# A change to a kernel

A Trainium2 kernel in raw Bass. Each change is traced through the code before it is run; then its result is given, and at the end why.

## The inputs

From the reference program:

~~~python
D_MODEL = 1024
BATCH = 1
SEQ = 256
DEPTH = 1
CHUNK = 64
Q_BLOCK = 128
HEAD_DIM = 64
D_MIX = D_MODEL
SB_HEADS = 8
SB_WIDTH = SB_HEADS * HEAD_DIM
RW_WIDTH = D_MIX - SB_WIDTH
RW_HEADS = RW_WIDTH // HEAD_DIM
DECAY_LORA = 64
AAA_LORA = 64
GATE_LORA = 128
RW_PROJ = 3 * RW_WIDTH + DECAY_LORA + AAA_LORA + GATE_LORA
PROJ_WIDTH = 3 * SB_WIDTH + RW_PROJ
D_FF = 2816
FFN_HALF = 0.5
RMS_EPS = 1e-6
LNX_EPS = 64e-5
GRID_W = 64
CTX_LEN = 256
EPS = 1e-6
N_HEADS = 8
HEAD_DIM_2 = D_MODEL // 16
QK_W = N_HEADS * 2 * HEAD_DIM_2
V_W = N_HEADS * 2 * HEAD_DIM_2
ATTN_SCALE = HEAD_DIM_2 ** -0.5
ROT_FREQS = HEAD_DIM_2 // 4
ROPE_BASE = 10000.0
LAMBDA_STD = 0.1
F_GROUPS = 4
F_GROUP_DIM = D_MODEL // 8
F_W = F_GROUPS * F_GROUP_DIM
Q_OFF = 0
K_OFF = Q_OFF + QK_W
V_OFF = K_OFF + QK_W
F_OFF = V_OFF + V_W
GA_OFF = F_OFF + F_W
GF_OFF = GA_OFF + D_MODEL
PROJ_W = GF_OFF + D_MODEL
N_GROUPS = 4
EXPERTS_PER_GROUP = 4
N_EXPERTS = N_GROUPS * EXPERTS_PER_GROUP
def setup_inputs(seed=0):
    out = dict(first_inputs(seed))
    for name, value in second_inputs(seed + 1).items():
        if name != "x":
            out[name + "_2"] = value
    return out
def setup_inputs(seed=0):
    import zlib
    import numpy as np
    out = dict(_drawn_inputs(seed))
    spreads = {}
    factors = {'sb_q_norm': 3.624,
     'sb_k_norm': 3.914,
     'rw_w2': 5.597,
     'rw_a0': 3.681,
     'rw_k_k': 4.615,
     'rw_k_a': 3.308,
     'rw_ln_w': 3.91,
     'rw_ln_b': 8.0,
     'norm_ffn2': 3.319,
     'b_mod_2': 3.524,
     'norm1_g_2': 8.0,
     'norm2_g_2': 6.545,
     'lam_q1_2': 64.0,
     'lam_k1_2': 64.0,
     'lam_q2_2': 5.192,
     'lam_k2_2': 4.702,
     'subln_g_2': 8.0,
     'b_router_group_2': 8.0,
     'b_router_expert_2': 8.0,
     'final_g_2': 8.106}
    for name, (base, spread) in spreads.items():
        noise = np.random.default_rng([zlib.crc32(name.encode()), seed]).standard_normal(out[name].shape)
        drawn = base * np.exp(spread * noise) if base else spread * noise
        out[name] = __import__('jax').numpy.asarray(drawn.astype(out[name].dtype))
    for name, factor in factors.items():
        out[name] = (out[name] * factor).astype(out[name].dtype)
    return out
~~~

## The kernel

This version passes the check below. Parts that the changes do not touch are left out, as marked.

~~~python
from contextlib import ExitStack
import numpy as np
import concourse.bass as bass
from concourse import mybir
P = 128
F32 = mybir.dt.float32
F32R = mybir.dt.float32r
U32 = mybir.dt.uint32
ACT = mybir.ActivationFunctionType
ALU = mybir.AluOpType
AX_X = mybir.AxisListType.X
T = 256
TT = T // P
D = 1024
KT = D // P
# ... lines 16 to 18 left out
CH = 64
NCH = T // CH
E = 16
# ... lines 22 to 27 left out
SLOT = 2048
RING = 6
HI_RING = 3
# ... lines 31 to 109 left out
def build(nc, a, out):
    ctx = ExitStack()
    with ctx:
# ... lines 113 to 151 left out
        def S(name):
            group = base.get(name, (name, 0))[0]
            if group not in sems:
                sems[group] = ctx.enter_context(nc.semaphore(group))
            return sems[group]
        def W(name, n):
            before = base.get(name, (name, 0))[1]
            return S(name), n + before if before else n
        def sb(name, shape):
            return ctx.enter_context(nc.sbuf_tensor(name, shape, F32))
        def with_r(name, shape):
            whole = sb(name, shape)
            offset = nc.sbuf_base - 4 * int(np.prod(shape[1:]))
            return whole, nc.alloc_sbuf_tensor_at(name + "_r", shape, F32R, offset=offset)
        ring, ring_r = with_r("ring", [P, RING * SLOT])
# ... lines 167 to 169 left out
        hall, hall_r = with_r("hall", [P, 2, KT, T])
        gb = sb("gb", [P, 2, D])
        arena, arena_r = with_r("arena", [P, 27 * 1024])
        modc = sb("modc", [P, 48])
        small = sb("small", [P, 72])
        ps = ctx.enter_context(nc.psum_tensor("ps", [P, 8, 512], F32))
# ... lines 176 to 178 left out
        def V(name, i=0):
            at, _ = VEC_AT[name]
            return vec[:, at + i:at + i + 1]
        def A(blk, n=1024, off=0):
            return arena[:, blk * 1024 + off:blk * 1024 + off + n]
# ... lines 184 to 188 left out
        def slot(n):
            return ring[:, (n % RING) * SLOT:(n % RING + 1) * SLOT]
        def cols(n):
# ... lines 192 to 197 stand in the diff
            return AR(blocks[n % HI_RING], SLOT)
        def lo(n):
            return ring_r[:, (n % RING) * SLOT:(n % RING + 1) * SLOT]
        def n_split(n):
            return n if n < N_WIN else n - (N_FFN2 - N_WIN)
        def hi_cols(n):
            return hi(n).rearrange("p (k n) -> p k n", k=KT)
        def lo_cols(n):
            return lo(n).rearrange("p (k n) -> p k n", k=KT)
# ... lines 207 to 216 left out
        tag_of_norm = {"f1": "n1", "f2": "n3"}
        norm_after = {"n2": "x1_done", "n3": "x2_done", "n4": "x3_done", "n5": "x4_done"}
        N_FFN1 = 0
        N_WIN = N_FFN1 + 3 * FFC
        N_WOUT = N_WIN + 13
        N_FFN2 = N_WOUT + 4
        N_WIN2 = N_FFN2 + 3 * FFC
# ... lines 224 to 227 left out
        N_EXP = N_O2 + 4
# ... lines 229 to 234 left out
        def ffn_chunks(i):
            use = [n_gate(i), n_up(i)] + ([n_down(i - 1)] if i else [])
            return [n for n in use if n + HI_RING < 3 * FFC]
# ... lines 238 to 240 left out
        wmod, wmod_2 = ([A(j, 2048).rearrange("p (k n) -> p k n", k=KT) for j in js] for js in ((0, 2), (4, 6)))
        mod_acc, mod_acc_2, ctx_acc = A(4, 4096), A(8, 2048), A(10, 2048)
        mod_prod = [A(2, 2048).rearrange("p (k n) -> p k n", k=KT)] * 2
        sg = A(19).rearrange("p (b n) -> p b n", b=2)
# ... lines 245 to 251 stand in the diff
        ubuf = A(4, 1028).rearrange("p (b f n) -> p b f n", b=2, f=2)
        ushift = A(4, 512, 1028).rearrange("p (f n) -> p f n", f=2)
# ... lines 254 to 260 left out
        ab_t, rb_t, ak_t, rk_t = (A(j).rearrange("p (i n) -> p i n", n=CH) for j in (6, 7, 8, 9))
# ... lines 262 to 267 left out
        inv_t, inv_tt, inv_x = (A(j).rearrange("p (i n) -> p i n", n=CH) for j in (23, 11, 15))
        level_a = [A(j).rearrange("p (i n) -> p i n", n=CH) for j in (20, 21)]
# ... lines 270 to 279 left out
        both_hi, both_lo = AR(23, 4096).rearrange("p (c k n) -> p c k n", c=2, k=KT), hall_r
# ... lines 281 to 293 left out
        heads_hi, heads_lo, y_mix_hi, y_mix_lo = (AR(j, 2048).rearrange("p (k n) -> p k n", k=8)
# ... lines 295 to 297 left out
        SLOTS = 64
        w_route, row_f = A(9, 160).rearrange("p (k n) -> p k n", k=KT), A(9, 1044, 160)[0:1, :]
        h_sel = A(0).rearrange("p (k n) -> p k n", k=KT)
# ... lines 301 to 313 left out
        w_gu = [a[k].rearrange("e (k p) n -> e p k n", p=P) for k in ("w_exp_gate_2", "w_exp_up_2")]
        w_dn = a["w_exp_down_2"].rearrange("e (k p) n -> e p k n", p=P)
# ... lines 316 to 320 left out
        def _(sp):
            def load(n, src, it=None, per=0):
                if n >= RING:
                    sp.wait_ge(*W("w_used", at(n - RING + 1, it, per)))
                view = slot(n).rearrange("p (k n) -> p k n", k=src.shape[1])
                sp.dma_start(view, src).then_inc(S(f"w_in_slot{n % RING}"), 16)
# ... lines 327 to 330 left out
            def ffn(n0, tag):
                def chunk(i, it=None):
                    load(n0 + n_gate(i), c256(tag + "_gate", at(i, it, 2)), it, 6)
                    load(n0 + n_up(i), c256(tag + "_up", at(i, it, 2)), it, 6)
                    if i >= 1:
                        load(n0 + n_down(i - 1), r256(tag + "_down", at(i - 1, it, 2)), it, 6)
                for i in range(FFN_PEEL):
                    chunk(i)
                with sp.Fori(0, FFN_LOOP) as it:
# ... lines 340 to 343 left out
                load(n0 + n_down(FFC - 1), r256(tag + "_down", FFC - 1))
            for t in range(TT):
                sp.dma_start(x[:, t, :], a["x"][t * P:(t + 1) * P, :]).then_inc(S(f"x_in{t}"), 16)
            ffn(N_FFN1, "ffn1")
            for j, c in enumerate([6 + c for c in RW_ORDER] + list(range(6))):
                load(N_WIN + j, c256("w_in", c))
            for c in range(4):
                load(N_WOUT + c, r256("w_out", c))
            ffn(N_FFN2, "ffn2")
            W2_ORDER = (4, 5, 6, 7, 0, 1, 2, 3) + tuple(range(8, 22))
            for j, c in enumerate(W2_ORDER):
                load(N_WIN2 + j, c256("w_in_2", c))
            for c in range(2):
                load(N_FO + c, w_four[:, :, c * 512:(c + 1) * 512])
            for c in range(4):
# ... lines 359 to 378 stand in the diff
            sp.wait_ge(*W("stored", 16 * 2))
        @block.gpsimd
        def _(pool):
            def modulate(tag, places, pairs, first, vectors):
                n = len(vectors)
                def load(b, col):
                    pool.dma_start(places[b], w_cols["w_mod_2"][:, :, bass.ds(col, 256)]).then_inc(
                        S(f"wmod_in{b}_{tag}"), 16)
                def chunk(b, it, done, load_next=True):
                    before = 2 * done + b
                    for i, (prod, o) in enumerate(vectors):
                        prod = prod[b]
                        pool.wait_ge(*W("mod_prod_" + tag, it * (2 * n) + (before * n + i + 1)))
                        pool.tensor_tensor(prod[:, 0:4, :], prod[:, 0:4, :], prod[:, 4:8, :], ALU.add).then_inc(
                            S("mod_half_" + tag), 1)
                        pool.wait_ge(*W("mod_half_" + tag, it * (4 * n) + (2 * (before * n + i) + 1)))
                        pool.tensor_tensor(prod[:, 0:2, :], prod[:, 0:2, :], prod[:, 2:4, :], ALU.add).then_inc(
                            S("mod_half_" + tag), 1)
                        pool.wait_ge(*W("mod_half_" + tag, it * (4 * n) + (2 * (before * n + i) + 2)))
                        pool.tensor_tensor(o[:, bass.ds(it * 512 + (done * 512 + b * 256), 256)], prod[:, 0, :],
                                           prod[:, 1, :], ALU.add).then_inc(S("mod_kept_" + tag), 1)
                    pool.wait_ge(*W("mod_kept_" + tag, it * (2 * n) + (before + 1) * n))
                    if load_next:
                        load(b, it * 512 + (first + 512 * (done + 1) + b * 256))
                load(0, first)
                load(1, first + 256)
                with pool.Fori(0, pairs - 1) as it:
# ... lines 406 to 411 left out
            pool.wait_ge(*W("w_used", N_FFN1 + 3 * FFC))
            pool.memset(r_scan, 1.0).then_inc(S("reset_ones"), 1)
            pool.wait_ge(*W("reset_ones", 1))
            pool.memset(r_scan.rearrange("p (c n) -> p c n", n=CH)[:, :, 0:1], 0.0).then_inc(S("reset_mask"), 1)
# ... lines 416 to 419 left out
            for m in (inv_t, inv_tt):
                pool.tensor_copy(m, C("eye_st").unsqueeze(1).broadcast_to([P, 16, CH])).then_inc(S("inv_init"), 1)
            pool.wait_ge(*W("sb_expo", 4))
            for level in range(6):
# ... lines 424 to 429 stand in the diff
                                           [P, 8, CH]), ALU.mult).then_inc(S("level_a"), 1)
            pool.wait_ge(*W("inv_x", 12))
            pool.memset(A(20, 2048), 0.0).then_inc(S("u_zero"), 1)
            pool.wait_ge(*W("w_used", N_FFN2))
# ... lines 434 to 439 left out
        def _(pe):
            def weight(n, it=None, per=0):
                pe.wait_ge(*W(f"w_in_slot{n % RING}", at(16 * (n // RING + 1), it, 16 * per // RING)))
            def split_weight(n, it=None, per=0):
                pe.wait_ge(*W("w_lo", at(n_split(n) + 1, it, per)))
            def mm(out_, lhsT, rhs, start=True, stop=True, group=False):
                return pe.matmul(out_, lhsT, rhs, start=start, stop=stop, skip_group_check=group)
            def norm_transposes(tag, b0=0, src=None):
                for t in range(TT):
                    pe.wait_ge(*W(tag + "_scaled", t + 1))
                    for k in range(KT):
                        m = pe.transpose(ps[:, b0 + k // 2, (k % 2) * T + t * P:(k % 2) * T + (t + 1) * P],
                                         (xn if src is None else src)[:, t, k * P:(k + 1) * P], ident)
                        if t == TT - 1 and k % 2:
                            m.then_inc(S(tag + "_turned"), 1)
            def normed(tag):
                pe.wait_ge(*W(tag + "_cols_v", 4))
                pe.wait_ge(*W(tag + "_cols_a", 4))
# ... lines 458 to 462 left out
            def ffn(n0, tag):
                def half(n, bank, it, first=False):
# ... lines 465 to 472 left out
                    m.then_inc(S("w_used"), 1)
                def down(i, it=None):
# ... lines 475 to 485 left out
                    m.then_inc(S("w_used"), 1)
# ... lines 487 to 508 left out
            def out_rows(n0, c):
                weight(n0 + c)
                for f, t in last_first(c == 3, range(2)):
                    lhs = mix[c // 2][:, 2 * (c % 2) + f, :]
                    for h in range(2):
                        m = mm(ps[:, 4 + 2 * t + h, :], lhs[:, t * P:(t + 1) * P],
                               rows(n0 + c)[:, f, h * 512:(h + 1) * 512],
# ... lines 516 to 518 left out
                m.then_inc(S("w_used"), 1)
# ... lines 520 to 524 left out
            norm_transposes("n1", 4)
            ffn(N_FFN1, "f1")
            pe.wait_ge(*W("mod_kept_1", 16))
            pe.wait_ge(*W("consts", 16))
            pe.wait_ge(*W("gate_rows", 32))
            pe.wait_ge(*W("f1_hidden", FFC))
            mod_columns(16, mod_acc[:, D:3 * D]).then_inc(S("mod_sums"), 1)
            for g in range(2):
                for h in range(2):
                    bank = 1 + h if g == 0 else (3 if h == 0 else 0)
                    if bank == 0:
                        pe.wait_ge(*W("mod_cols", 1))
                    first = 3 * g * D + h * 512
                    mm(ps[:, bank, :], ones, mod_acc[:, first:first + 512], stop=False)
# ... lines 539 to 547 stand in the diff
                weight(n)
                if j >= 4:
                    pe.wait_ge(*W("win_copied", j - 3))
                for f in range(2):
                    for k in range(KT):
                        if token_major:
                            m = mm(ps[:, j % 4, f * 256:(f + 1) * 256], h_t[:, k, f * P:(f + 1) * P],
                                   cols(n)[:, k, :], start=k == 0, stop=k == KT - 1)
                        else:
                            m = mm(ps[:, j % 4, f * T:(f + 1) * T], cols(n)[:, k, f * P:(f + 1) * P], h_t[:, k, :],
                                   start=k == 0, stop=k == KT - 1)
                m.then_inc(S("w_used"), 1)
            lora_w, lora_a, lora_g = small_w["w2"], small_w["a2"], small_w["g2"]
            def four(b0, f, sem):
                for k in range(4):
                    m = f(ps[:, b0 + k // 2, (k % 2) * T:(k % 2 + 1) * T], k)
                    if k % 2:
                        m.then_inc(S(sem), 1)
# ... lines 566 to 589 left out
            def by_token(src, b0, sem):
                for t in range(TT):
                    for k in range(4):
                        m = pe.transpose(ps[:, b0 + t, k * P:(k + 1) * P], src[:, k, t * P:(t + 1) * P], ident)
                    m.then_inc(S(sem), 1)
# ... lines 595 to 612 left out
            def gram(src, t, b0, sem):
                for h in range(8):
# ... lines 615 to 618 left out
                    if h % 4 == 3:
                        m.then_inc(S(sem), 1)
# ... lines 621 to 672 left out
            def inv(level, t, what):
                for h in range(8):
                    i = 8 * t + h
                    w, r, bank = {"x": (level_a[level % 2], inv_t, t), "t": (inv_tt, inv_x, 2),
                                  "tt": (inv_x, inv_tt, 3)}[what]
                    for q in range(2):
                        half = slice(q * CH, (q + 1) * CH)
                        m = mm(ps[half, bank, h * CH:(h + 1) * CH], w[half, i, :], r[half, i, :])
                m.then_inc(S("inv_" + what), 1)
            for level in range(6):
                for t in range(TT):
                    pe.wait_ge(*W("level_a", 2 * level + t + 1))
                    if level == 0:
                        pe.wait_ge(*W("inv_init", 2))
                        pe.wait_ge(*W("sb_expo", 4))
# ... lines 688 to 703 stand in the diff
                rows_ = slice(base, base + CH)
                pe.wait_ge(*W("tt_added", 12))
                if c:
                    pe.wait_ge(*W("state", c))
                for h in range(8):
                    o = ps[rows_, 0, h * CH:(h + 1) * CH]
# ... lines 710 to 714 left out
                for h in range(8):
                    m = mm(ps[rows_, 1, h * CH:(h + 1) * CH], inv_tt[:, 8 * t + h, :],
# ... lines 717 to 752 left out
            def product(j, group, part=slice(0, 2)):
# ... lines 754 to 775 left out
                if part.stop == 2:
                    m.then_inc(S("w_used"), 1)
# ... lines 778 to 847 left out
            for c in range(2):
# ... lines 849 to 855 left out
                m.then_inc(S("w_used"), 1)
            for c in range(4):
# ... lines 858 to 866 left out
                m.then_inc(S("w_used"), 1)
            for c in range(4):
                n = N_O2 + c
                split_weight(n)
                pe.wait_ge(*W("y_mix_lo", c + 1))
# ... lines 872 to 879 left out
                m.then_inc(S("w_used"), 1)
            norm_transposes("n5", 4)
            normed("n5")
            pe.wait_ge(*W("route_in", 48))
            for t in range(TT):
                for k in range(KT):
# ... lines 886 to 890 left out
            before = C("causal")[:, 0:P]
            sel = rt(4).rearrange("p (t e) -> p t e", t=TT)
            mm(ps[:, 1, 0:16], before, sel[:, 0, :])
            mm(ps[:, 1, 16:32], before, sel[:, 1, :], stop=False)
# ... lines 895 to 902 left out
            def scatter(i, sem=None):
# ... lines 904 to 906 left out
                for t in range(TT):
                    for h in range(2):
                        m = mm(ps[:, 4 + 2 * t + h, :], pick_t[:, t, :], y_e[:, h * 512:(h + 1) * 512], start=False,
# ... lines 910 to 915 stand in the diff
                pe.wait_ge(*W("picked", i + 1))
                for k in range(KT):
# ... lines 918 to 923 left out
                pe.wait_ge(*W("h_sel_v", i * 4 + 4))
                pe.wait_ge(*W("h_sel_a", i * 4 + 4))
# ... lines 926 to 937 stand in the diff
                    m = pe.transpose(ps[:, 3, t * P:(t + 1) * P], pick_g[:, t, :], ident)
                m.then_inc(S("pick_turned"), 1)
# ... lines 940 to 942 left out
                m.then_inc(S("hs_turned"), 1)
                pe.wait_ge(*W("hs_t", i + 1))
# ... lines 945 to 957 stand in the diff
            for h in range(2):
                m = mm(ps[:, h, :], ones[0:1, :], row_f[:, h * 512:(h + 1) * 512])
            m.then_inc(S("final_gain"), 1)
        @block.scalar
        def _(act):
            def f(out_, in_, func, **kw):
                return act.activation(out_, in_, func, **kw)
            def norm(tag):
                for t in range(TT):
                    if tag == "n1":
                        act.wait_ge(*W(f"x_in{t}", 16))
                    else:
                        act.wait_ge(*W(norm_after[tag], 2 * (t + 1)))
                    f(xn[:, t, :], x[:, t, :], ACT.Square, accum_out=ssum[:, t:t + 1]).then_inc(S(tag + "_ss"), 1)
                    act.wait_ge(*W(tag + "_ss", t + 1))
                    f(rstd[:, t:t + 1], ssum[:, t:t + 1], ACT.Sqrt, scale=1.0 / D, bias=EPS_COL).then_inc(
                        S(tag + "_root"), 1)
            def norm_cols(tag, gain, shift=None, b0=0, c=1):
                for k in range(4, 8):
                    act.wait_ge(*W(tag + "_turned", k // 2 + 1))
                    f(hall[:, c, k, :], ps[:, b0 + k // 2, (k % 2) * T:(k % 2 + 1) * T], ACT.Identity,
                      scale=gain(k), bias=shift(k) if shift else 0.0).then_inc(S(tag + "_cols_a"), 1)
            def norm_cols_hi(tag, gain):
                for k in range(KT):
                    act.wait_ge(*W(tag + "_turned", k // 2 + 1))
                    f(h_hi[:, k, :], ps[:, 4 + k // 2, (k % 2) * T:(k % 2 + 1) * T], ACT.Copy,
# ... lines 984 to 990 stand in the diff
            act.dma_start(vec[:, :], a["vectors"]).then_inc(S("vec_in"), 16)
# ... lines 992 to 1004 stand in the diff
                    S("gate_rows"), 16)
            def ffn(n0, tag):
                def chunk(i, it=None):
                    act.wait_ge(*W("w_used", at(n0 + n_gate(i) + 1, it, 6)))
# ... lines 1009 to 1011 left out
                    for n in ffn_chunks(i):
                        split(n0 + n + HI_RING, it, 6)
                for i in range(FFN_PEEL):
                    chunk(i)
                with act.Fori(0, FFN_LOOP) as it:
                    chunk(FFN_PEEL, it)
                    chunk(FFN_PEEL + 1, it)
# ... lines 1019 to 1024 stand in the diff
                    act.wait_ge(*W("gates_summed", 2 * g + h + 1))
                    f(gb[:, g, h * 512:(h + 1) * 512], ps[:, bank, :], ACT.Copy).then_inc(S("gates_kept"), 1)
# ... lines 1027 to 1034 stand in the diff
                if j < 7:
                    if j >= 2:
                        act.wait_ge(*W("shifted", j - 1))
                    elif j == 0:
                        act.wait_ge(*W("ubuf_zero", 1))
                    o = ubuf[:, j % 2, :, 1:T + 1]
                elif j < 11:
# ... lines 1042 to 1050 left out
            for k in range(4):
                act.wait_ge(*W("lora_w", k // 2 + 1))
                f(sig_w[:, k, :], ps[:, 4 + k // 2, (k % 2) * T:(k % 2 + 1) * T], ACT.Sigmoid,
                  bias=V("rw_w0", k)).then_inc(S("sig_w"), 1)
            for k in range(4):
                act.wait_ge(*W("lora_a", k // 2 + 1))
                f(av[:, k, :], ps[:, 6 + k // 2, (k % 2) * T:(k % 2 + 1) * T], ACT.Sigmoid,
                  bias=V("rw_a0", k)).then_inc(S("sig_a"), 1)
# ... lines 1059 to 1065 left out
            f(w_end, w_in_.rearrange("p k (c n) -> p k c n", n=CH)[:, :, :, CH - 1], ACT.Copy).then_inc(
# ... lines 1067 to 1125 left out
                act.wait_ge(*W("sb_o", 2 * j + 2))
                f(sq[:, 2 * j:2 * j + 2, :], ps[:, 4 + j, :].rearrange("p (f n) -> p f n", f=2),
                  ACT.Square).then_inc(S("sbo_sq"), 1)
# ... lines 1129 to 1141 stand in the diff
                rows_ = slice((c % 2) * CH, (c % 2 + 1) * CH)
                act.wait_ge(*W("rec_rhs", c + 1))
                act.wait_ge(*W("u_zero", 1))
                f(rhs_z[rows_, c % 2, :], ps[rows_, 0, :], ACT.Copy).then_inc(S("rhs_kept"), 1)
                act.wait_ge(*W("rec_y", c + 1))
                f(y_rw[:, :, c * CH:(c + 1) * CH], ps[:, 2 + c % 2, 0:256].rearrange("p (k n) -> p k n", k=4),
# ... lines 1148 to 1155 left out
            for n in range(HI_RING):
                split(N_FFN2 + n)
            norm("n3")
            norm_cols_hi("n3", lambda k: V("norm_ffn2", k))
# ... lines 1160 to 1165 left out
            ffn(N_FFN2, "f2")
# ... lines 1167 to 1182 left out
            for j in range(22):
                act.wait_ge(*W("w_used", N_WIN2 + j + 1))
# ... lines 1185 to 1194 left out
                else:
                    o = f_t if j < 14 else ga if j < 18 else gf
                    first = 2 * ((j - 12) % 2 if j < 14 else (j - 14) % 4)
                    f(o[:, first:first + 2, :], halves(b0), ACT.Copy).then_inc(S("w2_copied"), 1)
# ... lines 1199 to 1236 left out
            act.dma_start(row_f, a["rows"][:, 0:1044]).then_inc(S("route_in"), 16)
# ... lines 1238 to 1279 left out
            n_r = act.value_load(n_rounds[0:1, 0:1].bitcast(U32), min_val=1, max_val=4)
            with act.Fori(0, n_r * (E // 2)) as i:
# ... lines 1282 to 1285 left out
                for e in range(2):
                    half = slice(e * SLOTS, (e + 1) * SLOTS)
                    act.wait_ge(*W("w_used", i * 12 + (N_EXP + 4 * e + 2)))
# ... lines 1289 to 1291 left out
                act.wait_ge(*W("w_used", i * 12 + (N_EXP + 12)))
# ... lines 1293 to 1300 left out
        def _(v):
# ... lines 1302 to 1307 left out
            def norm_rows(tag):
                for t in range(TT):
                    v.wait_ge(*W(tag + "_root", t + 1))
                    link(v.reciprocal(rstd[:, t:t + 1], rstd[:, t:t + 1]))
                    ts(xn[:, t, :], x[:, t, :], rstd[:, t:t + 1], None, ALU.mult).then_inc(
                        S(tag + "_scaled"), 1)
            def split(n, it=None, per=0):
                v.wait_ge(*W("w_hi", at(n_split(n) + 1, it, per)))
                tt(lo(n), slot(n), hi(n), ALU.subtract).then_inc(S("w_lo"), 1)
# ... lines 1317 to 1321 left out
            def norm_cols(tag, gain, shift=None, b0=0, c=1):
                for k in range(4):
                    v.wait_ge(*W(tag + "_turned", k // 2 + 1))
                    src = ps[:, b0 + k // 2, (k % 2) * T:(k % 2 + 1) * T]
                    o = hall[:, c, k, :]
                    if shift:
                        m = ts(o, src, gain(k), shift(k), ALU.mult, ALU.add)
                    else:
                        m = ts(o, src, gain(k), None, ALU.mult)
                    m.then_inc(S(tag + "_cols_v"), 1)
            def add_rows(tag, used, scale):
                tile_0_of = {"x1_done": 1, "x2_done": 2, "x3_done": 3}
                for t in range(TT):
                    v.wait_ge(*(W("w_used", used) if t else W("tile_0", tile_0_of[tag])))
                    for h in range(2):
                        s = slice(h * 512, (h + 1) * 512)
                        stt(x[:, t, s], ps[:, 4 + 2 * t + h, :], scale, x[:, t, s], ALU.mult, ALU.add).then_inc(
# ... lines 1339 to 1355 left out
            def ffn(n0, tag):
                def chunk(i, it=None):
                    ahead = [n0 + n + HI_RING for n in ffn_chunks(i)]
                    for n in ahead[:1]:
                        split(n, it, 6)
                    v.wait_ge(*W("w_used", at(n0 + n_up(i) + 1, it, 6)))
                    v.wait_ge(*W(tag + "_silu", at(i + 1, it, 2)))
                    if i >= 2:
                        v.wait_ge(*W("w_used", at(n0 + n_down(i - 2) + 1, it, 6)))
# ... lines 1365 to 1372 left out
                    for n in ahead[1:]:
                        split(n, it, 6)
# ... lines 1375 to 1378 left out
                with v.Fori(0, FFN_LOOP) as it:
                    chunk(FFN_PEEL, it)
                    chunk(FFN_PEEL + 1, it)
# ... lines 1382 to 1390 stand in the diff
            def mod_columns(pieces):
                for j, bias, gain in pieces:
                    at_b, g0 = VEC_AT["b_mod_2"][0] + bias, VEC_AT[gain][0]
                    c_ = modc[:, 16 * j + 8:16 * j + 16]
# ... lines 1395 to 1408 stand in the diff
                    v.wait_ge(*W("shifted", j))
                u = ubuf[:, j % 2, :, 1:T + 1]
                link(tt(ushift, ubuf[:, j % 2, :, 0:T], u, ALU.subtract))
                for f in range(2):
# ... lines 1413 to 1416 left out
                    m = stt(o, ushift[:, f, :], V("rw_mu", tile), u[:, f, :], ALU.mult, ALU.add)
# ... lines 1418 to 1422 left out
            v.tensor_tensor_scan(cum.rearrange("p k n -> p (k n)"), r_scan, sig_w.rearrange("p k n -> p (k n)"),
                                 0.0, ALU.mult, ALU.add).then_inc(S("cum"), 1)
# ... lines 1425 to 1428 left out
            for k in range(4):
                ts(kk[:, k, :], xk[:, k, :], V("rw_k_k", k), None, ALU.mult).then_inc(S("kk_raw"), 1)
            v.wait_ge(*W("sig_a", 4))
            for k in range(4):
                m = ts(kf[:, k, :], av[:, k, :], 1.0, V("rw_k_a", k), ALU.subtract, ALU.mult)
            link(m)
            link(stt(kf, kf, 1.0, xk, ALU.add, ALU.mult))
# ... lines 1436 to 1474 left out
            stt(kn, kn, V("sb_k_norm"), sb_sq_k, ALU.mult, ALU.mult).then_inc(S("kn"), 1)
            v.wait_ge(*W("w_end", 1))
            for sem, ab, rb, b0 in (("gram_b", ab_t, rb_t, 0), ("gram_k", ak_t, rk_t, 4)):
                for j in range(4):
                    v.wait_ge(*W(sem, j + 1))
                    src = ps[:, b0 + j, :].rearrange("p (i w n) -> p i w n", w=2, n=CH)
                    for w, o, mask in ((0, ab, "strict"), (1, rb, "incl")):
                        tt(o[:, 4 * j:4 * j + 4, :], src[:, :, w, :],
                           C(mask).unsqueeze(1).broadcast_to([P, 4, CH]), ALU.mult).then_inc(S(sem + "_masked"), 1)
            both = lambda name: C(name).unsqueeze(1).broadcast_to([P, 2, 384])
            def sb_softplus(p):
                g = p % 2
                v.wait_ge(*W("sb_ln", p + 1))
                link(stt(sb_sp[g], ps[:, 2 * g:2 * g + 2, 0:384], 0.0, sb_e[g], ALU.max, ALU.add))
                tt(sb_sp[g], sb_sp[g], both("causal"), ALU.mult).then_inc(S("sb_sp"), 1)
            def sb_exponent(p):
# ... lines 1491 to 1494 left out
                stt(sb_att[g], ps[:, 2 * g:2 * g + 2, 0:384], 0.0, both("causal_add"), ALU.min,
                    ALU.add).then_inc(S("sb_expo"), 1)
# ... lines 1497 to 1502 left out
            v.wait_ge(*W("sbo_root", 1))
            link(v.reciprocal(kn, kn))
# ... lines 1505 to 1519 stand in the diff
                rows_ = slice((c % 2) * CH, (c % 2 + 1) * CH)
                v.wait_ge(*W("rec_u", c + 1))
                v.wait_ge(*W("u_zero", 1))
                v.tensor_copy(u_z[rows_, c % 2, :], ps[rows_, 1, :]).then_inc(S("u_kept"), 1)
                if c < NCH - 1:
                    v.wait_ge(*W("rec_state", c + 1))
                    sums = ps[:, 4, 0:256].rearrange("p (k n) -> p k n", k=4)
                    if c:
                        v.wait_ge(*W("rec_y", c))
                        link(tt(state_sum, sums, state[:, c % 2, :, :], ALU.add))
# ... lines 1530 to 1536 left out
            for k in range(4):
                m = ts(bonus[:, k, :], bonus[:, k, :], V("rw_ln_b", k), None, ALU.add)
# ... lines 1539 to 1542 left out
            for k in range(4):
                m = stt(y_c[:, k, :], y_c[:, k, :], V("rw_ln_w", k), g_rw[:, k, :], ALU.mult, ALU.mult)
# ... lines 1545 to 1548 left out
            tt(mix[1], y_n, bonus, ALU.add).then_inc(S("rw_out"), 1)
# ... lines 1550 to 1568 left out
            ts(small[:, 44:45], V("subln_g_2"), 1.0 - LAM_INIT, None, ALU.mult).then_inc(S("head_gain"), 1)
# ... lines 1570 to 1582 left out
            for j in range(8):
# ... lines 1584 to 1591 left out
                if j < 4:
                    tt(k_all[:, 2 * j:2 * j + 2, T:2 * T], rope_raw[g], rope_sh[g], ALU.add).then_inc(
# ... lines 1594 to 1612 left out
            def combine(n):
# ... lines 1614 to 1623 left out
                stt(o, probs[n % 4][:, 1, :], s_[:, 1:2], o, ALU.mult, ALU.add).then_inc(S("att_a"), 1)
# ... lines 1625 to 1661 left out
            for c in range(2):
                v.wait_ge(*W("w_used", N_FO + c + 1))
# ... lines 1664 to 1667 left out
            for c in range(4):
# ... lines 1669 to 1671 left out
                v.wait_ge(*W("w_used", N_AO + c + 1))
                link(tt(ga[:, s2, :], ga[:, s2, :], ps[:, 4 + c, :].rearrange("p (f n) -> p f n", f=2), ALU.mult))
                tt(y_mix[:, s2, :], y_mix[:, s2, :], ga[:, s2, :], ALU.add).then_inc(S("y_mix"), 1)
                split(N_O2 + c)
                v.wait_ge(*W("y_mix_hi", c + 1))
                tt(y_mix_lo[:, s2, :], y_mix[:, s2, :], y_mix_hi[:, s2, :], ALU.subtract).then_inc(
                    S("y_mix_lo"), 1)
            def add_gated(tag, gate, b0, used=None):
                for t in range(TT):
                    v.wait_ge(*(W("moe_sum", t + 1) if used is None else W("w_used", used) if t else
                                W("tile_0", 4)))
                    for h in range(2):
                        s = slice(h * 512, (h + 1) * 512)
                        link(tt(gated[:, t, s], ps[:, b0 + 2 * t + h, :], gb[:, gate, s], ALU.mult))
                        tt(x[:, t, s], x[:, t, s], gated[:, t, s], ALU.add).then_inc(S(tag), 1)
# ... lines 1687 to 1720 left out
            tt(rt(4), rt(13), rt(16), ALU.add).then_inc(S("chosen"), 1)
# ... lines 1722 to 1736 left out
            for r in range(4):
                tab = lambda m: m[:, 32 * r:32 * r + 32].rearrange("p (e t) -> p e t", t=TT)
                ts(tab(pos_tab), turned(rt(20)), -float(SLOTS * r), None, ALU.add).then_inc(S("tables"), 1)
# ... lines 1740 to 1763 left out
            n_r = v.value_load(n_rounds[0:1, 0:1].bitcast(U32), min_val=1, max_val=4)
            with v.Fori(0, n_r * (E // 2)) as i:
                v.wait_ge(*W("gathered", i * 2 + 2))
                for k in range(4):
                    ts(h_sel[:, k, :], ps[:, 0, k * P:(k + 1) * P], mod(3, k), mod(2, k), ALU.mult,
                       ALU.add).then_inc(S("h_sel_v"), 1)
                for e in range(2):
                    half = slice(e * SLOTS, (e + 1) * SLOTS)
                    v.wait_ge(*W("w_used", i * 12 + (N_EXP + 4 * e + 4)))
# ... lines 1773 to 1777 left out
                v.wait_ge(*W("w_used", i * 12 + (N_EXP + 12)))
# ... lines 1779 to 1800 left out
~~~

## The check

Each version is built for the chip and then run in the instruction-level simulator with its race detector on. The run must end, and the outputs must be finite and agree with the reference within bounds. A version can fail by a data race, a semaphore race, a deadlock, NaN or inf, wrong values, a read of memory that it has not written, or a refusal by the build. The simulator fills memory that was never written with NaN and refuses most reads of bytes that still belong to an earlier tile.

## Change 1, to the kernel above

~~~diff
--- before.py
+++ after.py
@@ -192,6 +192,16 @@
             return slot(n).rearrange("p (k n) -> p k n", k=KT)
         def rows(n):
             return slot(n).rearrange("p (k n) -> p k n", k=2)
+        PAIR = 12
+        def exp_slot(m):
+            if m < RING:
+                return slot(N_EXP + m)
+            return A(11 + 2 * (m - RING), SLOT)
+        def exp_loaded(m):
+            if m < RING:
+                s = (N_EXP + m) % RING
+                return S(f"w_in_slot{s}"), 16 * len(range(s, N_EXP, RING))
+            return S(f"w_in_more{m - RING}"), 0
         def hi(n):
             blocks = (15, 13, 17) if n < N_WIN2 else (15, 0, 17) if n < N_GATES else (
                 (19, 0, 21) if n < N_FO else (11, 21, 6))
@@ -245,7 +255,7 @@
         hid, hid_lo, hid_hi = (m.rearrange("p (b f n) -> p b f n", b=2, f=2) for m in (A(20), AR(20), AR(12)))
         h_lo, h_hi = hall_r[:, 0], hall_r[:, 1]
         xn = A(25, 2048).rearrange("p (t n) -> p t n", t=TT)
-        gate_rows = A(25, 2048)
+        gate_rows = A(23, 2048)
         rw_x = {0: tiles(0), 4: tiles(1), 8: tiles(2)}
         xr, xk, xv = rw_x[0], rw_x[4], rw_x[8]
         x_wa, x_g, t_w, s_g = (A(3, 256, 256 * j) for j in range(4))
@@ -359,20 +369,33 @@
                 load(N_AO + c, c256("w_attn_out_2", c))
             for c in range(4):
                 load(N_O2 + c, r256("w_out_2", c))
-            def expert_pair(e0, it):
+            def expert_pair(e0, it, first=False):
+                def load_expert(m, src):
+                    if first and m < RING:
+                        sp.wait_ge(*W("w_used", N_EXP + m - RING + 1))
+                    elif first:
+                        if m == RING:
+                            sp.wait_ge(*W("y_mix_lo", 4))
+                            sp.wait_ge(*W("w_used", N_EXP))
+                    else:
+                        sp.wait_ge(*W("w_used", it * PAIR + (N_EXP + m - PAIR + 1)))
+                    sp.dma_start(exp_slot(m).rearrange("p (k n) -> p k n", k=src.shape[1]), src).then_inc(
+                        exp_loaded(m)[0], 16)
                 for e in range(2):
                     for w in range(2):
                         for c in range(2):
-                            load(N_EXP + 4 * e + 2 * w + c,
-                                 w_gu[w][bass.ds(e0 + e, 1), :, :, c * 256:(c + 1) * 256].squeeze(0), it, 12)
+                            load_expert(4 * e + 2 * w + c,
+                                        w_gu[w][bass.ds(e0 + e, 1), :, 4 * c:4 * c + 4, :].squeeze(0))
                 for e in range(2):
                     for c in range(2):
-                        load(N_EXP + 8 + 2 * e + c, w_dn[bass.ds(e0 + e, 1), :, 2 * c:2 * c + 2, :].squeeze(0), it, 12)
+                        load_expert(8 + 2 * e + c, w_dn[bass.ds(e0 + e, 1), :, 2 * c:2 * c + 2, :].squeeze(0))
+            expert_pair(0, 0, True)
+            with sp.Fori(1, E // 2 - 1) as pair:
+                expert_pair(pair * 2, pair)
             sp.wait_ge(*W("rounds", 1))
             n_r = sp.value_load(n_rounds[0:1, 0:1].bitcast(U32), min_val=1, max_val=4)
-            with sp.Fori(0, n_r) as r:
-                with sp.Fori(0, E // 2) as pair:
-                    expert_pair(pair * 2, r * (E // 2) + pair)
+            with sp.Fori(E // 2 - 1, n_r * (E // 2)) as i:
+                expert_pair((i % (E // 2)) * 2, i)
             sp.wait_ge(*W("final", 2))
             for t in range(TT):
                 sp.dma_start(out[t * P:(t + 1) * P, :], xn[:, t, :]).then_inc(S("stored"), 16)
@@ -424,6 +447,7 @@
                 for t in range(TT):
                     if level >= 2:
                         pool.wait_ge(*W("inv_x", 2 * (level - 2) + t + 1))
+                        pool.wait_ge(*W("tt_added", 2 * (level - 2) + t + 1))
                     s8 = slice(8 * t, 8 * t + 8)
                     pool.tensor_tensor(level_a[level % 2][:, s8, :], ab_t[:, s8, :],
                                        C("levels")[:, level * CH:(level + 1) * CH].unsqueeze(1).broadcast_to(
@@ -539,9 +563,9 @@
                     m = mm(ps[:, bank, :], ones[0:1, :], gate_rows[0:1, g * D + h * 512:g * D + h * 512 + 512],
                            start=False)
                     m.then_inc(S("gates_summed"), 1)
+            norm_transposes("n2", 4)
+            normed("n2")
             pe.wait_ge(*W("gates_kept", 4))
-            norm_transposes("n2")
-            normed("n2")
             h_t = hall[:, 1]
             def project(j, token_major=False):
                 n = N_WIN + j
@@ -688,16 +712,13 @@
                     else:
                         pe.wait_ge(*W("t_added", 2 * level + t - 1))
                     inv(level, t, "x")
-                for t in range(TT):
-                    pe.wait_ge(*W("x_kept", 2 * level + t + 1))
-                    if level:
-                        pe.wait_ge(*W("tt_added", 2 * level + t - 1))
+                for t in range(TT if level else 0):
+                    pe.wait_ge(*W("x_kept", 2 * level + t - 1))
+                    pe.wait_ge(*W("tt_added", 2 * level + t - 1))
                     if level < 5:
-                        if 2 * level + t:
-                            pe.wait_ge(*W("t_added", 2 * level + t))
+                        pe.wait_ge(*W("t_added", 2 * level + t))
                         inv(level, t, "t")
-                    if 2 * level + t:
-                        pe.wait_ge(*W("tt_added", 2 * level + t))
+                    pe.wait_ge(*W("tt_added", 2 * level + t))
                     inv(level, t, "tt")
             for c in range(NCH):
                 t, base = c // 2, (c % 2) * CH
@@ -910,6 +931,9 @@
                                stop=False, group=True)
                     if sem:
                         m.then_inc(S(sem), 1)
+            def expert_weight(m, i):
+                sem, before = exp_loaded(m)
+                pe.wait_ge(sem, i * 16 + (before + 16))
             pe.wait_ge(*W("rounds", 1))
             n_r = pe.value_load(n_rounds[0:1, 0:1].bitcast(U32), min_val=1, max_val=4)
             with pe.Fori(0, n_r * (E // 2)) as i:
@@ -926,12 +950,13 @@
                 for e in range(2):
                     for w in range(2):
                         for c in range(2):
-                            n = N_EXP + 4 * e + 2 * w + c
-                            weight(n, i, 12)
-                            for k in range(KT):
-                                m = mm(ps[e * SLOTS:(e + 1) * SLOTS, w, c * 256:(c + 1) * 256],
-                                       h_sel[:, k, e * SLOTS:(e + 1) * SLOTS], cols(n)[:, k, :], start=k == 0,
-                                       stop=k == KT - 1)
+                            n = 4 * e + 2 * w + c
+                            expert_weight(n, i)
+                            w_ = exp_slot(n).rearrange("p (k n) -> p k n", k=4)
+                            for k in range(4):
+                                m = mm(ps[e * SLOTS:(e + 1) * SLOTS, w, :],
+                                       h_sel[:, 4 * c + k, e * SLOTS:(e + 1) * SLOTS], w_[:, k, :],
+                                       start=c == 0 and k == 0, stop=c == 1 and k == 3)
                             m.then_inc(S("w_used"), 1)
                 pe.wait_ge(*W("picked_g", i + 1))
                 for t in range(TT):
@@ -945,13 +970,14 @@
                 pe.wait_ge(*W("pick_t", i + 2))
                 for e in range(2):
                     for c in range(2):
-                        n = N_EXP + 8 + 2 * e + c
-                        weight(n, i, 12)
+                        n = 8 + 2 * e + c
+                        expert_weight(n, i)
+                        w_ = exp_slot(n).rearrange("p (k n) -> p k n", k=2)
                         for f in range(2):
                             for h in range(2):
                                 m = mm(ps[e * SLOTS:(e + 1) * SLOTS, 2 + h, :],
                                        hs_t[:, 2 * c + f, e * SLOTS:(e + 1) * SLOTS],
-                                       rows(n)[:, f, h * 512:(h + 1) * 512], start=c == 0 and f == 0,
+                                       w_[:, f, h * 512:(h + 1) * 512], start=c == 0 and f == 0,
                                        stop=c == 1 and f == 1, group=True)
                         m.then_inc(S("w_used"), 1)
             scatter(n_r * (E // 2), "moe_sum")
@@ -984,7 +1010,7 @@
                       scale=gain(k)).then_inc(S(tag + "_hi"), 1)
             def split(n, it=None, per=0):
                 act.wait_ge(*W(f"w_in_slot{n % RING}", at(16 * (n // RING + 1), it, 16 * per // RING)))
-                if n >= HI_RING:
+                if n_split(n) >= HI_RING and not N_FFN2 <= n < N_FFN2 + HI_RING:
                     act.wait_ge(*W("w_used", at(n - HI_RING + 1, it, per)))
                 f(hi(n), slot(n), ACT.Copy).then_inc(S("w_hi"), 1)
             early = CONSTS["ident"][1] + CONSTS["eps"][1]
@@ -992,13 +1018,14 @@
             act.dma_start(cst[:, 0:early], a["consts"][:, 0:early]).then_inc(S("ident_in"), 16)
             act.wait_ge(*W("ident_in", 16))
             norm("n1")
-            for n in range(HI_RING):
-                split(N_FFN1 + n)
+            split(N_FFN1)
             act.dma_start(cst[:, early:], a["consts"][:, early:]).then_inc(S("consts"), 16)
             act.wait_ge(*W("vec_in", 16))
+            norm_cols_hi("n1", lambda k: V("norm_ffn1", k))
+            split(N_FFN1 + 1)
+            split(N_FFN1 + 2)
             c0 = VEC_AT["c_2"][0]
             f(vec[:, c0:c0 + 16], vec[:, c0:c0 + 16], ACT.Silu).then_inc(S("c_silu"), 1)
-            norm_cols_hi("n1", lambda k: V("norm_ffn1", k))
             for g in range(2):
                 first = ROW_AT["b_mod_2"][0] + (2 + 3 * g) * D
                 act.dma_start(gate_rows[0:1, g * D:(g + 1) * D], a["rows"][:, first:first + D]).then_inc(
@@ -1019,6 +1046,7 @@
                 for i in range(FFN_PEEL + 2 * FFN_LOOP, FFC):
                     chunk(i)
             ffn(N_FFN1, "f1")
+            norm("n2")
             for g in range(2):
                 for h in range(2):
                     bank = 1 + h if g == 0 else (3 if h == 0 else 0)
@@ -1027,8 +1055,7 @@
             act.dma_start(small_w["w2"][0:64, :], a["rw_w2"]).then_inc(S("small_w"), 16)
             act.dma_start(small_w["a2"][64:128, :], a["rw_a2"]).then_inc(S("small_w"), 16)
             act.dma_start(small_w["g2"], a["rw_g2"]).then_inc(S("small_w"), 16)
-            norm("n2")
-            norm_cols("n2", lambda k: V("norm_mix", k))
+            norm_cols("n2", lambda k: V("norm_mix", k), None, 4)
             def copy_out(j):
                 act.wait_ge(*W("w_used", N_WIN + j + 1))
                 bank = ps[:, j % 4, :].rearrange("p (f n) -> p f n", f=2)
@@ -1129,13 +1156,13 @@
             act.wait_ge(*W("sbo_ms", 2))
             f(kn, banks(6), ACT.Sqrt, bias=EPS_COL).then_inc(S("sbo_root"), 1)
             act.wait_ge(*W("sb_out", 4))
-            for level in range(6):
+            for level in range(1, 6):
                 for t in range(TT):
                     i = 2 * level + t
                     act.wait_ge(*W("inv_x", i + 1))
-                    if level:
-                        act.wait_ge(*W("inv_tt", i - 1))
-                        act.wait_ge(*W("inv_t", i - 1))
+                    if level > 1:
+                        act.wait_ge(*W("inv_tt", i - 3))
+                        act.wait_ge(*W("inv_t", i - 3))
                     f(inv_x[:, 8 * t:8 * t + 8, :], ps[:, t, :].rearrange("p (i n) -> p i n", n=CH),
                       ACT.Copy).then_inc(S("x_kept"), 1)
             for c in range(NCH):
@@ -1382,9 +1409,10 @@
                 for i in range(FFN_PEEL + 2 * FFN_LOOP, FFC):
                     chunk(i)
             norm_rows("n1")
-            for n in range(HI_RING):
-                split(N_FFN1 + n)
+            split(N_FFN1)
             norm_cols_lo("n1", lambda k: V("norm_ffn1", k))
+            split(N_FFN1 + 1)
+            split(N_FFN1 + 2)
             v.wait_ge(*W("c_silu", 1))
             ffn(N_FFN1, "f1")
             add_rows("x1_done", N_FFN1 + 3 * FFC, 0.5)
@@ -1395,14 +1423,14 @@
                     link(tt(modc[:, 16 * j:16 * j + 16], ps[:, 0, 16 * j:16 * j + 16], vec[:, at_b:at_b + 16],
                             ALU.add))
                     stt(c_, c_, 1.0, vec[:, g0:g0 + 8], ALU.add, ALU.mult).then_inc(S("mod_cols"), 1)
+            norm_rows("n2")
             v.wait_ge(*W("mod_sums", 1))
             mod_columns([(1, 24, "norm2_g_2")])
             v.wait_ge(*W("consts", 16))
             for q in range(2):
                 ts(small[:, 20 + q:21 + q], V("sb_q_norm"), C("half")[:, q:q + 1], 0.125, ALU.mult,
                    ALU.mult).then_inc(S("q_gain"), 1)
-            norm_rows("n2")
-            norm_cols("n2", lambda k: V("norm_mix", k))
+            norm_cols("n2", lambda k: V("norm_mix", k), None, 4)
             def shift(j):
                 v.wait_ge(*W("win_copied", j + 1))
                 if j:
@@ -1505,15 +1533,21 @@
             for k in range(4):
                 stt(mix[0][:, k, :], banks(4)[:, k, :], V("sb_out_norm", k), kn[:, k, :], ALU.mult,
                     ALU.mult).then_inc(S("sb_out"), 1)
-            for level in range(6):
+            for t in range(TT):
+                s8 = slice(8 * t, 8 * t + 8)
+                v.wait_ge(*W("inv_x", t + 1))
+                tt(inv_t[:, s8, :], inv_t[:, s8, :], ps[:, t, :].rearrange("p (i n) -> p i n", n=CH),
+                   ALU.add).then_inc(S("t_added"), 1)
+                tt(inv_tt[:, s8, :], inv_tt[:, s8, :], level_a[0][:, s8, :], ALU.add).then_inc(S("tt_added"), 1)
+            for level in range(1, 6):
                 for t in range(TT):
                     i = 2 * level + t
                     s8 = slice(8 * t, 8 * t + 8)
                     if level < 5:
-                        v.wait_ge(*W("inv_t", i + 1))
+                        v.wait_ge(*W("inv_t", i - 1))
                         tt(inv_t[:, s8, :], inv_t[:, s8, :], ps[:, 2, :].rearrange("p (i n) -> p i n", n=CH),
                            ALU.add).then_inc(S("t_added"), 1)
-                    v.wait_ge(*W("inv_tt", i + 1))
+                    v.wait_ge(*W("inv_tt", i - 1))
                     tt(inv_tt[:, s8, :], inv_tt[:, s8, :], ps[:, 3, :].rearrange("p (i n) -> p i n", n=CH),
                        ALU.add).then_inc(S("tt_added"), 1)
             for c in range(NCH):
~~~

### Trace

1. Diff in order.
- `exp_slot`/`exp_loaded`: expert chunks 0..5 use ring slots, 6..11 use arena blocks 11..22 with new semaphores `w_in_more0..5`.
- `gate_rows`: blocks 25-26 become 23-24.
- SP expert loads: gate/up chunks become [128,4,512]. A first pair, a loop over 1..6 and a loop from 7 replace the nested loops.
- Pool: `tt_added` wait before `level_a` reuse.
- PE: `n2` transposes go to banks 4-7, before the `gates_kept` wait. Inverse level 0 loses its `t` and `tt` products. Expert matmuls accumulate over two chunks.
- ACT: the first split precedes `norm_cols_hi`; `split` loses a wait for three chunks; `norm("n2")` is earlier; `x_kept` starts at level 1.
- DVE: matching split, `n2` and inverse changes.

2. Chunk numbers. FFC = 2816/256 = 11, so N_WIN=33, N_WOUT=46, N_FFN2=50, N_WIN2=83. The loads of 22, 2, 4 and 4 chunks give N_FO=105, N_AO=107, N_O2=111, N_EXP=115.

3. Do expert semaphore counts match? m=0 uses slot 115%6=1. `len(range(1,115,6))` = 19 loads precede it, so PE waits 304+16 at i=0. m=5 is slot 0, with `range(0,115,6)` = 20 loads, wait 336. For m=6 the wait is 16, then 32. Each of the 12 buffers has its own semaphore, and only one of its DMAs is in flight. That matters because the Trainium skill's DMA page warns that two in-flight DMAs sharing a semaphore can satisfy a wait early.

4. Buffer reuse. First pair, m=0 waits `w_used` 110, and m=5 waits 115. For it=1, m=0 the wait is 12+104=116, pair 0's first use; m=11 gives 127, its last use. At it=7, m=0 it is 84+104=188 = 115+72+1, pair 6's first use. The last trip with n_r=1 is i=7, expert `(7 % 8)*2` = 14. With n_r=2, i=8 returns to expert 0. No pair is skipped or doubled. SP waits for `rounds` after pair 6, which needs PE progress; PE passes its own `rounds` wait independently, so there is no cycle.

5. Do blocks 11..22 still hold anything live? `hi(n)` for O2 gives 11, 21, 6, 11. SP waits `w_used` 115 before m=6, covering every PE read of them, and `y_mix_lo` 4 covers the DVE side. Printed MoE tensors are `h_sel` in block 0, `w_route` and `row_f` from block 9 into block 10 (offset 1044+160, ending 1204), and `xn` in 25-26. The places of `gated`, `y_e`, `hs_t` and `pick_g` are left out, so nothing printed collides.

6. Expert arithmetic. A gate chunk holds k = 4c..4c+3 for all 512 columns: 4*512 = 2048 = SLOT. PE uses `h_sel[:, 4 * c + k, ...]`, starts only at c=0,k=0, and stops at c=1,k=3. One full 512-column fp32 bank is the output. The two experts occupy partitions 0-63 and 64-127, different quadrants. ACT waits N_EXP+4e+2, after both chunks of w=0; DVE waits N_EXP+4e+4, after both of w=1. The sums are complete when read.

7. Does moving `n2` earlier create a cycle? ACT `norm("n2")` needs `x1_done` 2 and 4. DVE produces those before `norm_rows("n2")`, which needs `n2_root`. DVE then reaches `mod_columns`, releasing `mod_cols` for PE's bank 0 gate matmul. PE then does the gates and transposes. ACT copies gates after `n2_root`, then runs `norm_cols`. PE's `normed` wait needs those columns and PE has already issued the gates. The chain is acyclic.

8. Banks 4-7 held FFN sums. `n2_scaled` 1 comes from DVE after both tiles of `add_rows` on that queue; the Trainium skill calls the VectorE queue strict FIFO. All sums are read before the first transpose. Projection writes banks 0-3 after `gates_kept` 4, and bank 0's module-column read ended before `mod_cols` 1. `norm_cols` on both engines reads at b0=4.

9. `gate_rows` is read by PE until the last gate matmul. `xn` is now written by ACT during that period, in blocks 25-26, disjoint from 23-24. `inv_t` is block 23 but is initialised after the pool's later waits, some of them left out. `r_scan` is memset after `w_used` 33; its place is left out, though that wait suggests a region FFN1 used. `hid` 20, `hid_hi` 12, `sg` 19 and the `hi` blocks 13-18 miss 23-24.

10. Early splits. `w_hi` and `w_lo` still rise in chunk order 0,1,2. PE needs `n1` columns and chunk 0 first; neither ACT nor DVE waits on PE use of chunk 0 before producing 1 and 2. `c_silu` touches only the 16 columns `vec[:, c0:c0 + 16]`, from `c_2` on, and DVE still waits for it.

11. Is the removed `w_used` wait in `split` safe? For n=50,51,52, `hi` is blocks 17-18, 15-16, 13-14. The old waits were 48, 49, 50. The load waits still imply `w_used` 45, 46, 47. FFN1's own reads of these blocks finished at 33. `inv_x` (15) was last read before `rec_rhs`, which ACT has waited for. Other occupants near then, such as `y_n`, `bonus` and `mix`, have left-out addresses. The risk stays open but no printed line shows a conflict.

12. Inverse level 0 values. With both matrices the identity, the `x` product is level_a transposed. The old `t` product equalled it, and the old `tt` product was level_a itself. DVE adds `ps[:, t, :]` to `inv_t` and `level_a[0]` to `inv_tt`: same values. Its wait on `inv_x` t+1 also carries the pool's `level_a` and `inv_init` through PE.

13. Inverse counts. Level 1, t=0: PE waits `t_added` 1, runs x, then `x_kept` 1, which ACT's first copy gives. It waits `t_added` 2, so `inv_t` becomes 1, and DVE waits i-1=1. `inv_tt` becomes 1, again i-1. Level 2, t=0: ACT waits `inv_tt` 1 and `inv_t` 1, the last reads of that half of `inv_x`. Level 5, t=1: ACT waits 8 and 8; `inv_t` totals 2*4=8. DVE's final `inv_tt` wait is 10, the total. `tt_added` totals 2+10=12, as the recurrence needs.

14. Level 0 banks: PE rewrites bank 0 at level 1 only after `t_added` 1, and bank 1 after `t_added` 2. DVE reads bank 1 while PE may write bank 0. Pool overwrites `level_a[0]` at level 2 after `tt_added` 1 and 2, closing the new DVE read. The memset of blocks 20-21 follows those waits.

15. Totals changed: `x_kept` 12 to 10, `inv_t` 10 to 8, `inv_tt` 12 to 10. `W` adds offsets from `base`, whose contents are left out. If any of these precedes another name in a group, later waits would hang. Six more semaphores are also needed, with the count unseen.

16. Forecast: every traced count, bank and value agrees. The riskiest new access is the DVE read of `level_a[0]`, closed by `pool.wait_ge(*W("tt_added", 2 * (level - 2) + t + 1))`. The remaining doubt is the unseen `base` table and arena map. A pass is expected.

Verdict before the run: it passes the check (chance of passing: 70 in 100).

### Result

The version passed the check.

## Why change 1 passed

A near version failed with a data race:

~~~text
RaceCondition: Single-core race (core 0)
READ(arena) without proper synchronization with prior op WRITE(arena) which is Pool instruction #85, but this READ is only synchronized with Pool instructions through #81.
Prior Instruction I-537 :  PL TensorTensor wait:S[inv_x]>=1 out=[dt.float32@arena_set+20480:[[27648, 128], [1, 512]]] in=[dt.float32@arena_set+6144:[[27648, 128], [1, 512]], dt.float32@cst_set+1538:[[3862, 128], [0, 8], [1, 64]]] op=AluOpType.mult  update:S[level_a]++1
[cut]
~~~

From that version to this one (the hunks that bear on the fault; 6 others are left out):

~~~diff
--- before.py
+++ after.py
@@ -425,4 +448,5 @@
                     if level >= 2:
                         pool.wait_ge(*W("inv_x", 2 * (level - 2) + t + 1))
+                        pool.wait_ge(*W("tt_added", 2 * (level - 2) + t + 1))
                     s8 = slice(8 * t, 8 * t + 8)
                     pool.tensor_tensor(level_a[level % 2][:, s8, :], ab_t[:, s8, :],
~~~

Level 0 now has no `tt` product on PE. DVE itself adds `level_a[0][:, s8, :]` into `inv_tt`. At level 2 Pool writes `level_a[0]` again. `pool.wait_ge(*W("inv_x", 2 * (level - 2) + t + 1))` shows only that PE's x product is done, and DVE starts its read from that same increment. The added `pool.wait_ge(*W("tt_added", 2 * (level - 2) + t + 1))` makes Pool wait for tt_added 1 and 2, which DVE posts on the reads themselves.

The near version lacks this line; its message fits a DVE read of `level_a[0]`, though its PE and DVE lines are not printed. Its message names a Pool mult with `wait:S[inv_x]>=1`, writing 512 columns at arena+20480. That is block 20, first half: level 2, t=0. Five level products run from #81 (level 0, t=0) to #85. DVE's wait on inv_x 1 carries level_a 1, so only #81. The reader is likely the t=0 add into `inv_tt`; the message is cut before naming it. The rule, from the message: a read and a write of the same bytes need an order. The 6 hunks left out are not printed here; the added Pool wait alone orders this write after the DVE read.

On a chip. No chip run of this version is shown, and a pass in the simulator leaves that open.

The trace in hindsight. The forecast was right. Step 14 decided it: Pool's level 2 writes follow tt_added 1 and 2, which closes DVE's new read; step 16 names that access and that line. Recounted: N_EXP 115, slot waits 320 and 336, `w_used` 116, 127 and 188, split blocks 17, 15 and 13, inverse totals 8, 10 and 12. Steps 5, 9, 11 and 15 leaned on left-out lines: the arena map, the `base` table and the semaphore count. The pass settles those doubts for the simulated run: no conflict, hang or build refusal came from them. Trips with more than one round are settled only if the check's inputs reach them.

To carry over. When a shortcut moves a buffer's read to another engine, check that the writer reusing the buffer waits, directly or through another engine's wait, on a semaphore that the new reader posts, not only on the old reader's or on the one that merely starts the read.
